# A change to a kernel

A Trainium2 kernel in raw Bass. Each change is traced through the code before it is run; then its result is given, and at the end why.

## The inputs

From the reference program:

~~~python
D_MODEL = 2048
BATCH = 1
SEQ = 256
DEPTH = 1
CTX_LEN = 256
GRID_W = 64
N_MIXERS = 3
MIXER_NA = 0
MIXER_GMLP = 1
MIXER_CONV = 2
NA_HEADS = 16
HEAD_DIM = D_MODEL // NA_HEADS
WIN_H = 8
WIN_W = 16
QROWS = 2
GM_WIDTH = 2 * D_MODEL
GM_GROUPS = 16
GM_GROUP_DIM = GM_WIDTH // GM_GROUPS
GM_CHUNK = 128
FFN_DIM = 5504
N_MOD = 6
EPS = 1e-6
H_A = 8
DQK_A = 128
DV_A = 256
D_A = H_A * DV_A
QK_A = H_A * DQK_A
CHUNK = 64
CONV_K = 4
H_B = 16
D_NOPE = 128
D_ROPE = 64
D_HQK = D_NOPE + D_ROPE
D_VB = 128
D_B = H_B * D_VB
Q_LORA = 512
KV_LORA = 512
Q_BLOCK = 128
ROPE_THETA = 10000.0
NEG_INF = -1e30
SPLIT_SIZES = (QK_A, QK_A, D_A, D_A, H_A, H_A, D_A, Q_LORA, KV_LORA, D_ROPE, D_B, D_MODEL, D_MODEL)
N_IN = sum(SPLIT_SIZES)
_drawn_inputs = setup_inputs
def setup_inputs(seed=0):
    out = dict(first_inputs(seed))
    for name, value in second_inputs(seed + 1).items():
        if name != "x":
            out[name + "_2"] = value
    return out
def setup_inputs(seed=0):
    import zlib
    import numpy as np
    out = dict(_drawn_inputs(seed))
    spreads = {}
    factors = {'norm_mix_g': 8.0,
     'b_ada': 2.739,
     'na_q_g': 8.0,
     'na_k_g': 8.0,
     'na_rpb': 8.0,
     'ffn_conv_b': 8.0,
     'norm_g_2': 8.0,
     'mlstm_norm_g_2': 8.0,
     'q_lat_g_2': 8.0,
     'kv_lat_g_2': 8.0,
     'q_norm_g_2': 8.0,
     'k_norm_g_2': 8.0}
    for name, (base, spread) in spreads.items():
        noise = np.random.default_rng([zlib.crc32(name.encode()), seed]).standard_normal(out[name].shape)
        drawn = base * np.exp(spread * noise) if base else spread * noise
        out[name] = __import__('jax').numpy.asarray(drawn.astype(out[name].dtype))
    for name, factor in factors.items():
        out[name] = (out[name] * factor).astype(out[name].dtype)
    return out
~~~

## The kernel

This version passes the check below. Parts that the changes do not touch are left out, as marked.

~~~python
import numpy as np
import concourse.bass as bass
import concourse.mybir as mybir
F32 = mybir.dt.float32
F32R = mybir.dt.float32r
I32 = mybir.dt.int32
ALU = mybir.AluOpType
ACT = mybir.ActivationFunctionType
AX = mybir.AxisListType.X
T = 256
D = 2048
KC = 16
# ... lines 13 to 15 left out
ADA_W = 1024
NRAW = 5
FIRST = (156, 160, 164, 168, 186, 195, 199, 203)
NCH = 8
AHEAD = ((0, 0, 4, 0, 4, 0, 0, 0), (0, 0, 0, 0, 8, 0, 0, 0)) + 5 * ((0, 0, 8, 0, 0, 0, 0, 0),) + (8 * (0,),)
NSPL = 3
# ... lines 22 to 42 left out
        self.engine, self.seen = engine, {}
    def wait_ge(self, sem, val):
        if val > self.seen.get(id(sem), 0):
            self.seen[id(sem)] = val
            self.engine.wait_ge(sem, val)
class Chain:
    def __init__(self, sem):
        self.sem, self.n = sem, 0
    def up(self):
        self.n += 1
        return 1
def mat_tiles(w, segs, k0=0, nk=KC):
    width = sum(s[1] for s in segs)
    step = max(1, 1024 // width)
# ... lines 57 to 71 left out
    def add(name, g, w, segs, k0=0, nk=KC):
# ... lines 73 to 115 left out
        self.opens, self.closes, self.first, self.last = opens, closes, first, last
# ... lines 117 to 119 left out
        self.of = {(name, g): p for p, (name, g, *_) in enumerate(self.prods)}
# ... lines 121 to 123 left out
        up0 = sum(len(p[4]) for p in self.prods[self.of["up", 0]:self.of["down0", 0]])
# ... lines 125 to 129 left out
        late = [t for n in (3, 4, 2) for half in range(2) for t in ada_tiles(n * D + half * ADA_W)]
        plan += qkv[:20] + weave(qkv[20:], late)
        plan += rest[:n_wo]
        last = [t for c in range(5 * D, 6 * D, ADA_W) for t in ada_tiles(c)]
        up = rest[n_wo:n_wo + up0]
# ... lines 135 to 140 left out
        for at in (self.mat_at, self.ada_at, self.chunk_at):
# ... lines 142 to 145 left out
        self.landed, count, before = [], [0] * slots, [None] * slots
# ... lines 147 to 153 left out
        self.steps, self.at, m, self.tile0 = [], {}, 0, []
# ... lines 155 to 182 left out
        self.side = [[] for _ in self.steps]
        self.order, self.use = {}, {}
# ... lines 185 to 194 left out
    def put(self, where, plus, job, key, phase, uses=0):
        self.side[self.at[where] + plus].append((job, key, phase, uses))
# ... lines 197 to 207 left out
def schedule():
    P = Program()
# ... lines 210 to 212 left out
    for phase in range(3):
        P.put(("norm", 9, 0), 0, "rx", 0, phase)
    def mods(at, ch):
        for phase in range(2):
            for z in "xc":
                P.put(at, 0, "mod", (z, ch), phase)
    at = ("chunk", 7, 0)
    P.put(at, 0, "rows", 0, 0)
    for phase in (3, 4):
        P.put(at, 0, "rx", 0, phase)
    P.put(at, 0, "split_hi", 0, 0)
    for phase in (1, 2):
# ... lines 225 to 234 left out
        last = c == NCH - 1
# ... lines 236 to 253 left out
    at = ("early", NCH - 1, 7)
# ... lines 255 to 259 left out
        nxt, late = (("k", g, 0) if g > 1 else ("q", g + 1, 0)), 7 if g == 2 else 0
# ... lines 261 to 265 left out
        at, plus, to, at_mul = places.get(g, (("v", g, 0), (3, 3, 5, 8, 8), ("v", g, 0), (12, 13) if g == 2 else (11, 13)))
        for phase, n in enumerate(plus):
# ... lines 268 to 271 left out
        after = ("q", g + 1, 0) if g < 7 else ("wo", 0, 0)
        if g > 1:
            P.put(after, 0, "v_out", g, 0)
        plus = ((3, 4, 5, 6, 8, 9, 17, 18, 20, 21), (23, 24, 25, 26, 27, 28, 35, 36, 38, 39))
# ... lines 276 to 285 left out
    for s, step in enumerate(P.steps):
# ... lines 287 to 297 left out
    def turned(name, g, at, plus):
        P.put(at, plus, "turned", (name, g), 0, 1)
        P.put(at, plus + 1, "turned", (name, g), 1)
    def residual(name, nxt, plus, norm):
        for g in range(4):
            at, n = ((name, g + 1, 0), plus) if g < 3 else (nxt, 0 if norm else plus)
# ... lines 304 to 330 stand in the diff
    residual("down1", ("tail2", 0, 0), 0, "h")
    for i in range(8):
        if i < 6:
            turned("xh", i, ("down1", i // 2 + 1, 0), 6 + 3 * (i % 2))
        else:
# ... lines 336 to 342 stand in the diff
    for phase, n in ((0, 0), (1, 4), (2, 5), (5, 7), (6, 9), (3, 12), (4, 13)):
        P.put(("mqk", 0, 0), n, "small", 0, phase, phase in (1, 3))
    for z, nxt in enumerate((("lat", 1, 0), ("small", 0, 0))):
        for phase in range(2):
# ... lines 347 to 355 left out
        after = ("mqk", g + 1, 0) if g < 3 else ("sig", 0, 0)
# ... lines 357 to 362 left out
    after = {x: seq[i + 1] for i, x in enumerate(seq[:-1])}
# ... lines 364 to 366 left out
        nxt = (*after[x], 0)
# ... lines 368 to 394 left out
    for g in range(4):
        nxt = ("wb", g + 1, 0) if g < 3 else ("wout", 0, 0)
        P.put(nxt, 0, "wb_out", g, 0)
        for i in range(2):
            turned("y", 2 * g + i, nxt, 4 + 2 * i)
        P.put(("wout", g + 1, 0) if g < 3 else ("end", 0, 0), 0, "out", g, 0)
    P.count()
# ... lines 402 to 408 stand in the diff
        "lat1_hi", "m_centre", "m_qk", "m_a", "m_e", "m_den", "m_sq", "m_r", "qr_sq", "q_rope",
        "qn_sq", "kn_sq", "q_tok", "k_tok", "l_max", "l_exp", "l_sum", "gated", "ha_hi", "ob_hi",
        "rrow", "m_conv", "mv_ones", "grow", "zeros", "y_part", "y", "y_hi", "xo")
def build(nc, I, out):
    P = schedule()
    plan, steps = P.plan, P.steps
    base = 16512
    def at(name, shape, dt, kb):
        return nc.alloc_sbuf_tensor_at(name, shape, dt, offset=base + int(kb * KB))
    S = {n: nc.alloc_semaphore("s_" + n) for n in SEMS}
# ... lines 419 to 421 left out
    wh = [at(f"wh{i}", [128, 1024], F32R, 20 + 4 * i) for i in range(NSPL)]
    wl = [at(f"wl{i}", [128, 1024], F32R, 32 + 4 * i) for i in range(NSPL)]
    X = at("X", [128, KC, T], F32, 44)
    XT = at("XT", [128, 2, D], F32, 44)
    ada_acc = [at(f"ada_acc{i}", [128, ADA_W], F32, 60 + 4 * i) for i in range(2)]
    AHL = {w: at(f"AHL_{w}", [128, 2, ADA_W], F32R, kb) for w, kb in (("wo", 116), ("down0", 166))}
# ... lines 428 to 430 left out
    used = [68]
    def const(name, shape, dt=F32):
# ... lines 433 to 437 left out
    ident = const("ident", [128, 128])
    ones = const("ones", [128, 128])
    means = const("means", [128, 7])
    sel = const("sel", [128, 2])
# ... lines 442 to 447 left out
    MOD = const("MOD", [128, 6, KC])
# ... lines 449 to 454 left out
    g2 = const("g2", [128, KC])
# ... lines 456 to 468 left out
    RQ = const("RQ", [128, 2, 8])
# ... lines 470 to 472 left out
    xsq = const("xsq", [128, 2, 4])
    xss = const("xss", [128, 2])
    xr = const("xr", [128, 2])
# ... lines 476 to 478 left out
    A1 = const("A1", [128, 2, KC])
# ... lines 480 to 484 left out
    XC = at("XC", [128, KC, T], F32, 140)
# ... lines 486 to 501 left out
    EV = [at(f"EV{i}", [128, 2, T], F32, kb) for i, kb in enumerate((178, 66, 172, 192))]
    padt = at("padt", [120, 2, 128], F32, 192)
    rpbt = at("rpbt", [120, 2, 31], F32, 194)
# ... lines 505 to 513 stand in the diff
    CA = [at(f"CA{i}", [128, 2, T], F32, 154 + 2 * i) for i in range(2)]
    UP = [at(f"UP{i}", [128, 2, T], F32, 158 + 2 * i) for i in range(2)]
    CE = [at(f"CE{i}", [128, T], F32, 162 + i) for i in range(2)]
    HHL = at("HHL", [128, 2, KC, T], F32R, 76)
# ... lines 518 to 549 left out
    RROW = at("RROW", [128, T], F32, 178)
# ... lines 551 to 553 left out
    GA = at("GA", [128, 2, D], F32, 108)
    GB = at("GB", [128, 2, D], F32, 124)
    PG = [nc.alloc_psum_tensor(f"PG{i}", [128, 2, 512], F32) for i in range(2)]
    PS = [nc.alloc_psum_tensor(f"PS{i}", [128, 512], F32) for i in range(NB)]
# ... lines 558 to 565 stand in the diff
        return P.use[job, key, phase] + more
    def emptying(u):
        return S[f"side{u % NB}"]
    def free(u):
        return emptying(u), u // NB + (u % NB < 3)
    def full(u):
        return S["side"], u + 1
    def emptied(u):
        return emptying(u), u // NB + 1 + (u % NB < 3)
    def nth(job, key, phase):
        return P.order[job, key, phase] + 1
    def turn(name, g):
        return g if name == "k" and g < 2 else P.of[name, g] + 1
    def out_sem(name, g):
        return S[f"out{turn(name, g) % 2}"]
# ... lines 581 to 584 left out
    def result(name, g):
        return PG[turn(name, g) % 2]
    def q_result(g):
        return result("q", g)[:, 0, :]
# ... lines 589 to 594 stand in the diff
    def q_squares(g):
        return ESQ[g] if g < 2 else SQ[0]
# ... lines 597 to 611 left out
        return a.rearrange("p (a n) -> p a n", a=2)
    def cols4(a, g):
# ... lines 614 to 630 stand in the diff
        return RX[:, T:2 * T] if z == "c" else RX[:, 0:T]
# ... lines 632 to 643 left out
        for z, dst, src in (("x", X, I["xT"]), ("c", XC, I["ctxT"])):
# ... lines 645 to 670 left out
    def gpsimd(po):
# ... lines 672 to 674 left out
        for dst, src in consts:
# ... lines 676 to 684 left out
        for h in range(16):
# ... lines 686 to 688 left out
            for half in range(2):
                src = bass.AP(pad_dram, (h * 15 + 5 - half) * 128, [[1, 64], [128, 6], [1, 64]])
# ... lines 691 to 696 left out
        w.wait_ge(*product_done("wo", 0))
        po.dma_start(XT[:, :, :], I["x"].rearrange("(j p) d -> p j d", p=128)).then_inc(S["xtload"], 16)
        w.wait_ge(*product_done("wo", 3))
        po.dma_start(GATE["down0"][:, :], I["b_gate"][1:2, :].to_broadcast([128, D])).then_inc(S["gbias"], 16)
# ... lines 701 to 706 stand in the diff
            po.tensor_tensor(CE[b][:, :], CE[b][:, :], CA[b][:, 1, :], ALU.mult).then_inc(S["glu"], 1)
        w.wait_ge(*product_done("small", 0))
        for b in range(2):
            po.memset(MV[b][:, :, :, T:T + 1], 1.0).then_inc(S["mv_ones"], 1)
# ... lines 711 to 729 left out
    def tensor(pe):
# ... lines 731 to 776 left out
        def operands(name, k):
# ... lines 778 to 783 left out
            if name == "wo":
# ... lines 785 to 791 stand in the diff
                return HID[:, 0, k, :], HID[:, 1, k, :]
            if name in ("qr", "qn", "v", "kn", "v2"):
                z = name in ("v2", "kn")
                w.wait_ge(*emptied(use("turned", (f"lat{int(z)}", k // 2), 0)))
# ... lines 796 to 799 left out
            if name == "wb":
                w.wait_ge(*emptied(use("turned", ("ob", k // 2), 0)))
                return WHL[:, 0, k, :], WHL[:, 1, k, :]
            if name == "wout":
                w.wait_ge(*emptied(use("turned", ("y", k // 2), 0)))
# ... lines 805 to 824 stand in the diff
                for j, to in enumerate(dst):
                    end = pe.matmul(to[:, 0:T], lo[:, 128 * j:128 * j + 128], xh, start=False, stop=step.last,
                                    skip_group_check=True)
# ... lines 828 to 846 left out
        def piece(job, key, phase):
# ... lines 848 to 904 left out
            elif (job, phase) == ("k_sum", 0):
                w.wait_ge(S["k_sq"], 2 * key + 2)
                w.wait_ge(*free(u))
                for n in range(4):
                    end = pe.matmul(ps[32 * n:32 * n + 32, 0:T], ones[:, 0:32],
                                    k_squares(key, n // 2)[:, T * (n % 2):T * (n % 2) + T], start=True, stop=True,
                                    skip_group_check=True)
                end.then_inc(S["side"], 1)
            elif (job, phase) == ("k_mul", 0):
# ... lines 914 to 917 left out
                for t in range(2):
                    for n in range(2):
                        end = pe.matmul(ps[:, T * t:T * t + T], SEL[:, 2 * j + t, :], KRL[:, n, :], start=t == 0 and n == 0,
                                        stop=n == 1, skip_group_check=True)
                end.then_inc(S["side"], 1)
# ... lines 923 to 936 stand in the diff
                if phase == 0:
                    w.wait_ge(*out_done("q", g))
                    w.wait_ge(S["k_lo"], h + 1)
                    for t in range(2):
                        w.wait_ge(*free(u + t))
                        to, cols = bank(u + t)[:, :], slice(128 * t, 128 * t + 128)
# ... lines 943 to 953 left out
                elif phase == 8:
                    w.wait_ge(*out_done("v", g))
                    for t in range(2):
                        w.wait_ge(*emptied(use("attn", h, 6, t)))
                    w.wait_ge(*free(u))
                    for kc in range(4):
                        end = pe.matmul(ps[:, 0:256], VB[b][:, kc, 128 * hh:128 * hh + 128], PT[:, kc, :], start=kc == 0,
# ... lines 961 to 967 stand in the diff
                                    start=n == 0, stop=n == 1, skip_group_check=True)
                end.then_inc(S["side"], 1)
# ... lines 970 to 1007 left out
            elif (job, phase) == ("turned", 0):
                name, i = key
                src = turns[name][0]
                if name in ("lat0", "lat1"):
                    w.wait_ge(S["lat_r"], int(name[3]) + 1)
                elif name == "ha":
                    w.wait_ge(S["gated"], P.order["gate", ("silu", i // 2), 1] + 1)
                elif name == "ob":
                    w.wait_ge(S["gated"], P.order["gate", ("out", i // 2), 1] + 1)
# ... lines 1017 to 1036 stand in the diff
                w.wait_ge(S["k_tok" if k_side else "q_tok"], key + 1)
                rope = KRH if k_side else QRR
                for i in range(2):
                    w.wait_ge(*free(u + i))
                    for hh in range(2):
                        for n in range(2):
                            c0 = T * hh + 128 * n
# ... lines 1044 to 1046 left out
                for i in range(2):
                    for n in range(2):
                        c0 = T * i + 128 * n
# ... lines 1050 to 1082 left out
        for s, step in enumerate(steps):
# ... lines 1084 to 1091 left out
    def scalar(ac):
# ... lines 1093 to 1105 left out
        def piece(job, key, phase):
# ... lines 1107 to 1127 left out
            elif (job, phase) == ("ada_red", 2):
# ... lines 1129 to 1134 left out
                ac.activation(AHL["wo" if key < 6 else "down0"][:, 0, :], ada_acc[key % 2][:, :],
                              ACT.Copy).then_inc(S["ada_hi"], 1)
            elif job == "square":
                z, g = key
# ... lines 1139 to 1152 stand in the diff
                w.wait_ge(S["mod_t"], n + 1)
                ac.activation(mod_to(z, ch)[0], MT[n % 6][:, :], ACT.Identity, bias=shift(z, ch)).then_inc(S["mod_hi"], 1)
            elif (job, phase) == ("q_out", 0):
# ... lines 1156 to 1159 left out
                ps = q_result(g).rearrange("p (a n) -> p a n", n=64)
# ... lines 1161 to 1204 left out
            elif job == "attn":
                h, g = key, key // 2
                hh, b = h % 2, g % 2
                for t in range(2):
# ... lines 1209 to 1217 left out
                    elif phase == 7:
# ... lines 1219 to 1222 left out
                        ac.activation(rev(PT, 128 * t, [[1024, 128], [256, 4], [64, 2]]),
                                      bank(u)[:, :].rearrange("p (a c n) -> p a c n", a=4, c=2),
                                      ACT.Copy).then_inc(emptying(u), 1)
                if phase == 9:
                    u = use("attn", h, 8)
                    w.wait_ge(*full(u))
# ... lines 1229 to 1236 stand in the diff
                g, b = key, key % 2
                if g == 0:
                    w.wait_ge(S["convw"], 32)
# ... lines 1240 to 1245 stand in the diff
                                        scale=fcw[:, ch, 1:2])
                end.then_inc(S["centre"], 1)
            elif (job, phase) == ("up_out", 5):
# ... lines 1249 to 1253 left out
            elif (job, phase) == ("up_out", 6):
                g, b = key, key % 2
                if g >= 22:
                    w.wait_ge(*product_done("down0", 3))
                w.wait_ge(S["glu"], g + 1)
                ac.activation(HID[:, 0, g % 22, :], CE[b][:, :], ACT.Copy).then_inc(S["h_hi"], 1)
            elif (job, phase) == ("rope", 0) and key < 2:
# ... lines 1261 to 1269 stand in the diff
                for n in range(2):
                    ac.activation(KR1[:, n, :], bank(u)[:, 64 * n:64 * n + 64], ACT.Square, accum_out=krs[:, n:n + 1])
                ac.activation(KRR[:, :, :], bank(u)[:, 0:128].rearrange("p (a n) -> p a n", a=2),
                              ACT.Copy).then_inc(emptying(u), 1)
# ... lines 1274 to 1291 left out
                end.then_inc(out_sem("lat", key), 1)
# ... lines 1293 to 1412 left out
            elif job == "mla":
# ... lines 1414 to 1431 left out
                elif phase == 8:
# ... lines 1433 to 1435 left out
                    for n in range(2):
                        c0 = 2 * (h % 2) + 1 - n
                        end = ac.activation(OB[:, n, 128 * h:128 * h + 128], bank(u)[:, 128 * n:128 * n + 128], ACT.Copy,
                                            scale=lsum[:, c0:c0 + 1])
                    end.then_inc(emptying(u), 1)
            elif (job, phase) == ("turned", 1):
                (name, i), u = key, use("turned", key, 0)
                dst, gain = turns[name][1], turns[name][3]
                if name == "ha":
                    w.wait_ge(*emptied(use("mla", 15, 7)))
                elif name == "ob":
                    w.wait_ge(*product_done("mixb", 3))
                elif name == "xh":
                    w.wait_ge(*product_done("up", 42))
# ... lines 1450 to 1470 stand in the diff
                    for ch in range(2):
                        end = ac.activation(dst[:, 0, 2 * i + ch, :], bank(u)[:, T * ch:T * ch + T], ACT.Copy,
                                            scale=gain[:, 2 * i + ch:2 * i + ch + 1])
                end.then_inc(S[name + "_hi"], 1)
# ... lines 1475 to 1479 left out
        for s, step in enumerate(steps):
# ... lines 1481 to 1484 left out
    def vector(dv):
# ... lines 1486 to 1514 left out
                    dv.tensor_tensor(wl[n % NSPL][:, 0:x], src, wh[n % NSPL][:, 0:x], ALU.subtract).then_inc(S["lo"], 1)
                front[0] += 1
        def rsqrt(src, n, eps, sem=None, mean=1, to=None):
# ... lines 1518 to 1561 left out
        def piece(job, key, phase):
# ... lines 1563 to 1626 left out
            elif job == "norm":
# ... lines 1628 to 1632 left out
                rsqrt(xss[:, :], 2, 0.0, to=(xr[:, :], S["xr"], n))
            elif job == "presum":
                w.wait_ge(S["xsq"], 4 * P.order["norm", key, 0] + 3)
# ... lines 1636 to 1646 stand in the diff
                if n >= 6:
                    w.wait_ge(S["mod_lo"], n - 5)
                w.wait_ge(S["rx"], 1)
                w.wait_ge(S["gain"], ch // 2 + 1)
                src = (XC if z == "c" else X)[:, ch, :]
# ... lines 1652 to 1654 left out
            elif (job, phase) == ("mod", 1):
                z, ch = key
# ... lines 1657 to 1706 left out
                dv.tensor_tensor(KRL[:, 1, :], KY[:, :], KRL[:, 0, :], ALU.subtract).then_inc(S["k_rl"], 1)
# ... lines 1708 to 1717 left out
                dv.tensor_tensor(KL[g % 2][:, j, :], KBf[g % 2][:, j, :], KH[:, j, :], ALU.subtract).then_inc(S["k_lo"], 1)
# ... lines 1719 to 1751 left out
            elif job == "res":
# ... lines 1753 to 1760 left out
                dv.tensor_tensor(RTMP[:, 0, :], result(name, g)[:, 0, :], gate, ALU.mult).then_inc(c.sem, c.up())
                dv.tensor_tensor(RTMP[:, 1, :], result(name, g)[:, 1, :], gate, ALU.mult).then_inc(out_sem(name, g), 1)
                for j in range(2):
                    w.wait_ge(*((c.sem, c.n) if j == 0 else out_done(name, g)))
# ... lines 1765 to 1771 stand in the diff
                g, b, z = key, key % 2, phase - 3
                ch, u, dst = g + 43 * z, UP[b][:, z, :], CA[b][:, z, :]
# ... lines 1774 to 1786 left out
            elif (job, phase) == ("rope", 0):
# ... lines 1788 to 1819 left out
                src = ang_
                for part in TURN:
# ... lines 1822 to 1824 left out
                    src = t_
# ... lines 1826 to 1828 left out
                dv.tensor_scalar(t_, t_, -3.1415925, None, ALU.max).then_inc(S["rope"], 1)
# ... lines 1830 to 1836 stand in the diff
                w.wait_ge(c.sem, c.n)
                dv.tensor_scalar(gates[:, 0, :], gates[:, 0, :], gb[:, 0:1], None, ALU.add)
                dv.tensor_scalar(gates[:, 1, :], gates[:, 1, :], gb[:, 1:2], None,
                                 ALU.add).then_inc(out_sem("small", 0), 1)
# ... lines 1841 to 1877 left out
            elif (job, phase) == ("lat", 1):
                w.wait_ge(S["lat_sq"], key + 1)
                y = rsqrt(lss[:, 2 * key:2 * key + 2], 2, EPS, mean=512)
                dv.tensor_tensor(LTMP[:, :, :], LTMP[:, :, :], y.unsqueeze(2).to_broadcast([128, 2, 512]),
                                 ALU.mult).then_inc(S["lat_r"], 1)
# ... lines 1883 to 1889 stand in the diff
                dv.tensor_tensor(MU[b][:, :, :], result("mqk", g)[:, :, :].rearrange("p a (c n) -> p (a c) n", c=2),
                                 RROW[:, :].unsqueeze(1).to_broadcast([128, 4, T]), ALU.mult).then_inc(out_sem("mqk", g), 1)
            elif job == "m_conv" and 1 <= phase <= 2:
                g, b = key, key % 2
                pair = (2 * phase - 2, 2 * phase - 1)
                for k in (2, 1, 0):
                    d, before = 3 - k, c.n
                    for n, j in enumerate(pair):
                        ch = 8 * (j // 2) + 2 * g + j % 2
# ... lines 1899 to 1990 left out
            elif job == "mla":
# ... lines 1992 to 2009 left out
                elif phase == 4:
                    w.wait_ge(S["l_exp"], h + 1)
                    if h >= 2:
                        w.wait_ge(*emptied(use("mla", h - 2, 7)))
                    c0 = 2 * (h % 2)
                    dv.reciprocal(lsum[:, c0:c0 + 2], s1[:, 10:12]).then_inc(S["l_sum"], 1)
# ... lines 2016 to 2039 stand in the diff
                        end = dv.scalar_tensor_tensor(out=dst[:, 1, k, :], in0=src, scalar=gain[:, k:k + 1],
                                                      in1=dst[:, 0, k, :], op0=ALU.mult, op1=ALU.subtract)
                if gain is None:
# ... lines 2043 to 2081 left out
            dv.tensor_scalar(g, g, n ** -0.5, None, ALU.mult).then_inc(S["scales"], 1)
        for s, step in enumerate(steps):
# ... lines 2084 to 2148 left out
~~~

## The check

Each version is built for the chip and then run in the instruction-level simulator with its race detector on. The run must end, and the outputs must be finite and agree with the reference within bounds. A version can fail by a data race, a semaphore race, a deadlock, NaN or inf, wrong values, a read of memory that it has not written, or a refusal by the build. The simulator fills memory that was never written with NaN and refuses most reads of bytes that still belong to an earlier tile.

## Change 1, to the kernel above

~~~diff
--- before.py
+++ after.py
@@ -304,27 +304,29 @@
             P.put(at, n, "res", (name, g), 0)
             if norm:
                 late = 2 if norm == "h" else 0
-                P.put(("lat", 0, 0) if norm == "h" and g == 3 else at, n + late, "square", (norm, g), 0)
+                last = ("lat", 0, 0) if norm == "h" else ("up", 0, 0)
+                P.put(last if g == 3 else at, n + late, "square", (norm, g), 0)
                 if g == 2:
                     P.put(at, n + late + 3, "presum", norm, 0)
-    def normed(z, at, nxt):
-        P.put(at, 0, "warm", z, 0)
-        P.put(at, 0, "norm", z, 0)
-        for i in range(3):
-            P.put(at, 0, "scale", (z, i), 0)
-        for i, n in enumerate((-1, -1, -1, 0, 2, 4, 6, 8)):
-            where, plus = (at, 0) if n < 0 else (nxt, n)
-            P.put(where, plus, "turned", ("x" + z, i), 0, 2 if i == 0 else 1)
-            P.put(where, plus, "turned", ("x" + z, i), 1)
-            if i < 5:
-                P.put(where, plus, "scale", (z, i + 3), 0)
     residual("wo", ("tail", 0, 0), 8, "f")
     P.put(("wo", 2, 8), 0, "gain", "f", 0)
-    normed("f", ("tail", 0, 0), ("up", 0, 0))
+    for phase in range(2):
+        P.put(("wo", 2, 9), 0, "shift_f", 0, phase)
+    for i, (where, plus) in enumerate(((("wo", 2, 0), 10), (("wo", 2, 0), 12), (("wo", 3, 0), 0), (("wo", 3, 0), 2),
+                                       (("wo", 3, 0), 11), (("wo", 3, 0), 13), (("up", 0, 0), 3), (("up", 0, 0), 5))):
+        turned("xf", i, where, plus)
+    P.put(("up", 0, 0), 1, "norm", "f", 0)
+    for phase in range(2):
+        P.put(("up", 0, 0), 4 + phase, "rrow", "f", phase, phase == 0)
+    fin = [P.at["up", 0, 6 + 10 * k // 12] if k < 12 else P.at["up", 2, k - 12] for k in range(KC)]
+    for k in range(KC):
+        P.side[fin[k]] += [("fin", k, phase, 0) for phase in range(2)]
+    for k in range(KC):
+        P.side[fin[k] + 1].append(("fin", k, 2, 0))
     for g in range(43):
         nxt = ("down0", 0, 0) if g == 21 else ("down1", 0, 0) if g == 42 else ("up", max(g + 1, 2), 0)
         for phase in range(2):
-            P.put(("up", g if g > 1 else 0, KC - 1), 0, "up_out", g, phase)
+            P.put(("up", g if g > 1 else 0, KC - 1 - (g == 0)), 0, "up_out", g, phase)
         for phase, n in ((2, 0), (3, 1), (4, 2), (5, 8), (6, 12), (7, 14)):
             P.put(nxt, n + (g == 1), "up_out", g, phase)
     residual("down0", ("up", 22, 0), 1, None)
@@ -336,7 +338,7 @@
             turned("xh", i, ("lat", 0, 0), 2 * i - 10)
     P.put(("lat", 0, 12), 0, "norm", "h", 0)
     for phase in range(2):
-        P.put(("lat", 1, 4), phase, "rrow", 0, phase, phase == 0)
+        P.put(("lat", 1, 4), phase, "rrow", "h", phase, phase == 0)
     P.put(("down0", 0, 14), 0, "rope", 0, 0)
     P.put(("down0", 1, 14), 0, "rope", 1, 0)
     P.put(("down0", 2, 14), 0, "rope", 2, 0)
@@ -402,7 +404,7 @@
     return P
 SEMS = ("energy", "energy_row", "energy_sq", "rx", "rx_col", "rx_row", "early", "v_pe", "v_sum", "ada_sel", "ada_hi", "ada_lo", "cond", "const", "xload0", "xload1", "xload2", "xload3", "cload0", "cload1", "cload2", "cload3", "pad", "bias0", "bias1", "convw", "pos", "stored", "silu_c", "hi", "lo", "used",
         "ada_pe", "ada_dv", "ada_row", "side", "side0", "side1", "side2", "side3", "out0", "out1",
-        "dve", "act", "pool", "xtload", "gbias", "res", "xsq", "xr", "scaled0", "scaled1", "xf_hi", "xh_hi", "xlo", "sel", "k_r", "k_rh", "k_rl", "q_hi", "k_hi", "k_lo", "mod_t", "mod_hi", "mod_lo", "gain", "scales", "maxed", "exped", "weighed",
+        "dve", "act", "pool", "xtload", "gbias", "res", "xsq", "xr", "xf_hi", "xh_hi", "up0", "sh_hi", "sh_lo", "fin_p", "fin_d", "fin_hi", "fin_lo", "sel", "k_r", "k_rh", "k_rl", "q_hi", "k_hi", "k_lo", "mod_t", "mod_hi", "mod_lo", "gain", "scales", "maxed", "exped", "weighed",
         "o_hi", "biased", "masked", "l_mask", "q_sq", "k_sq", "rq",
         "centre", "gated_f", "glu", "u_hi", "conv", "h_hi", "h_lo",
         "rope", "tables", "kr_raw", "kr_tok", "kr_rot", "gate_a", "gate_b", "gate_d", "lat_sq", "lat_r", "lat0_hi",
@@ -505,9 +507,14 @@
     GATE = {"wo": at("G1", [128, D], F32, 108), "down0": at("G2", [128, D], F32, 192)}
     GATE["down1"] = GATE["down0"]
     RTMP = at("RTMP", [128, 2, 512], F32, 182)
-    HN = {"f": at("HNF", [128, 2, D], F32, 124), "h": at("HNH", [128, 2, D], F32, 166)}
-    MTF = [at(f"MTF{i}", [128, 2, T], F32, 186 + 2 * i) for i in range(2)]
+    XSQ = {"f": at("XSQF", [128, 2, 512], F32, 134), "h": at("XSQH", [128, 2, 512], F32, 166)}
+    HS = at("HS", [128, KC, T + 2], F32R, 116)
+    UL = [at(f"UL{k}", [128, T], F32R, (172 if k < 10 else 176 if k < 12 else 128) + k) for k in range(KC)]
+    RROWF = at("RROWF", [128, T], F32, 189)
+    WS = [at(f"WS{i}", [128, 2], F32, 190 + i / 8) for i in range(2)]
+    MTU = [at(f"MTU{i}", [128, T], F32, 144 + i) for i in range(4)]
     FHL = at("FHL", [128, KC, 2, T], F32R, 76)
+    XA = at("XA", [128, KC, 2, T], F32, 76)
     HID = at("HID", [128, 2, 22, T], F32R, 108)
     fcw = at("fcw", [128, 86, 3], F32, 152)
     fcb = at("fcb", [128, 86], F32, 153.25)
@@ -558,8 +565,7 @@
     PX = PS[3]
     pad_dram = nc.dram_tensor("pad_rpb", [16 * 15 * 128 + 256], F32)
     def xready(z, k):
-        u = use("turned", ("x" + z, k // 2), 0)
-        return emptied(u + k) if z == "f" and k < 2 else emptied(u)
+        return emptied(use("turned", ("x" + z, k // 2), 0))
     def bank(u):
         return PS[u % NB]
     def use(job, key, phase, more=0):
@@ -589,6 +595,8 @@
     def product_done(name, g):
         if name == "k" and g < 2:
             return S["early"], g + 1
+        if (name, g) == ("up", 0):
+            return S["up0"], 1
         return S["used"], P.done(name, g)
     def v_full(c, j):
         return (S["v_pe"], 3 * c + j + 1) if j < 3 else (S["used"], 2 * c + 2)
@@ -614,17 +622,17 @@
         return a[:, :, 512 * g:512 * g + 512]
     turns = {"lat0": (LTMP, LAT[:, 0, :, :, :], "lat0", glat[:, 0, :]), "lat1": (LTMP, LAT[:, 1, :, :, :], "lat1", glat[:, 1, :]),
              "ha": (HA, VHL, "ha", mg), "ob": (OB, WHL, "ob", None), "y": (GA, VHL, "y", None),
-             "xf": (HN["f"], FHL[:, :, :, :].rearrange("p k a t -> p a k t"), "f", A1[:, 0, :]), "xh": (XT, HHL, "h", g2)}
+             "xf": (XT, None, "f", A1[:, 0, :]), "xh": (XT, HHL, "h", g2)}
     def rev(tile, off, dims):
         return bass.AP(tile, off + 63, dims + [[-1, 64]])
     def raw_of(i):
         t = plan[i]
         return raw[P.slot[i]][:, 0:t[3] * sum(s[1] for s in t[4])]
-    def weights(step):
+    def weights(step, c=None):
         t = P.prods[step.p][4][step.m - P.tile0[step.p]]
         n = sum(s[1] for s in t[4])
-        m = step.m % NSPL
-        return (x[m][:, step.c * n:step.c * n + n] for x in (wh, wl))
+        m, c = step.m % NSPL, step.c if c is None else c
+        return (x[m][:, c * n:c * n + n] for x in (wh, wl))
     def norm_source(z, j):
         return (XC if z == "c" else X)[:, 4 * j:4 * j + 4, :]
     def rx(z):
@@ -701,6 +709,12 @@
         po.dma_start(posi[:, :], I["positions"]).then_inc(S["pos"], 16)
         po.dma_start(fcw[:, :, :], I["ffn_cw"]).then_inc(S["convw"], 16)
         po.dma_start(fcb[:, :], I["ffn_cb"]).then_inc(S["convw"], 16)
+        w.wait_ge(*emptied(use("rrow", "f", 0)))
+        for k in range(0, KC, 2):
+            w.wait_ge(*xready("f", k))
+            if k >= 4:
+                w.wait_ge(S["fin_lo"], k - 3)
+            po.tensor_tensor(MTU[k % 4][:, :], XA[:, k, 1, :], RROWF[:, :], ALU.mult).then_inc(S["fin_p"], 1)
         for g in range(43):
             b = g % 2
             w.wait_ge(S["gated_f"], g + 1)
@@ -785,7 +799,7 @@
                 w.wait_ge(*emptied(use("attn", k, 8)))
                 return OHL[:, 0, k, :], OHL[:, 1, k, :]
             if name == "up":
-                w.wait_ge(*xready("f", k))
+                w.wait_ge(S["fin_lo"], k + 1)
                 return FHL[:, k, 0, :], FHL[:, k, 1, :]
             if name in ("down0", "down1"):
                 w.wait_ge(S["h_lo"], k + 22 * (name == "down1") + 1)
@@ -805,20 +819,43 @@
                 return VHL[:, 0, k, :], VHL[:, 1, k, :]
             w.wait_ge(*xready("h", k))
             return HHL[:, 0, k, :], HHL[:, 1, k, :]
+        def first_up(step):
+            t = turn("up", 0)
+            if step.opens:
+                w.wait_ge(S["lo"], step.m + 1)
+            if step.k < 2:
+                w.wait_ge(S["sh_lo"], 1)
+                w.wait_ge(S[f"out{(t + step.k) % 2}"], (t + step.k) // 2)
+            if step.k in (0, 1, KC - 2, KC - 1):
+                todo = [(step.k - step.c + c, c, j) for c in range(2) for j in (step.c, step.c + 2)]
+            else:
+                todo = [(step.k, step.c, j) for j in range(4)]
+            for k, c, j in todo:
+                w.wait_ge(*xready("f", k))
+                hi, lo = (x[:, 128 * j:128 * j + 128] for x in weights(step, c))
+                to = PG[(t + j % 2) % 2][:, j // 2, :]
+                pe.matmul(to[:, 0:T + 2], hi, HS[:, k, :], start=k == 0, stop=False, skip_group_check=True)
+                pe.matmul(to[:, 0:T], hi, UL[k][:, :], start=False, stop=False, skip_group_check=True)
+                end = pe.matmul(to[:, 0:T + 2], lo, HS[:, k, :], start=False, stop=k == KC - 1, skip_group_check=True)
+            if step.k == KC - 2:
+                end.then_inc(S["up0"], 1)
+            if step.closes:
+                end.then_inc(S["used"], 1)
         def product(step):
             name, g, k0, nk, tiles = P.prods[step.p]
+            if (name, g) == ("up", 0):
+                first_up(step)
+                return
             t = turn(name, g)
             ps = PG[t % 2]
             if step.opens:
                 w.wait_ge(S["lo"], step.m + 1)
             if step.first:
                 w.wait_ge(S[f"out{t % 2}"], t // 2)
-                if (name, g) == ("up", 0):
-                    w.wait_ge(S[f"out{(t + 1) % 2}"], (t + 1) // 2)
             xh, xl = operands(name, step.k)
             hi, lo = weights(step)
             if name == "up":
-                dst = [PG[(t + j % 2) % 2][:, j // 2, :] if g == 0 else ps[:, j, :] for j in range(hi.shape[1] // 128)]
+                dst = [ps[:, j, :] for j in range(hi.shape[1] // 128)]
                 for j, to in enumerate(dst):
                     pe.matmul(to, hi[:, 128 * j:128 * j + 128], flat(FHL[:, step.k, :, :]), start=step.first, stop=False,
                               skip_group_check=True)
@@ -923,14 +960,6 @@
             elif job == "warm" and key == "s":
                 for n in range(16):
                     pe.matmul(PX[:, 0:128], ones[:, :], ones[:, :], start=True, stop=True)
-            elif job == "warm":
-                p = P.of["up" if key == "f" else "lat", 0]
-                t = p + 1
-                m = P.tile0[p]
-                w.wait_ge(S["lo"], m + 1)
-                w.wait_ge(S[f"out{t % 2}"], t // 2)
-                for n in range(28):
-                    pe.matmul(PG[t % 2][:, 0, :], wh[m % NSPL][:, 0:128], wh[m % NSPL][:, 0:512], start=True, stop=True)
             elif job == "attn":
                 h, g = key, key // 2
                 hh, b = h % 2, g % 2
@@ -961,7 +990,7 @@
                                         stop=kc == 3)
                     end.then_inc(S["side"], 1)
             elif (job, phase) == ("rrow", 0):
-                w.wait_ge(S["xr"], nth("norm", "h", 0))
+                w.wait_ge(S["xr"], nth("norm", key, 0))
                 w.wait_ge(*free(u))
                 for n in range(2):
                     end = pe.matmul(ps[:, 128 * n:128 * n + 128], per_token(n).to_broadcast([128, 128]), ident[:, :],
@@ -1017,20 +1046,14 @@
                 elif name == "xh":
                     w.wait_ge(S["res"], 2 * P.order["res", ("down1", i // 2), 0] + 2)
                 elif name == "xf":
-                    for n in range(2):
-                        w.wait_ge(S[f"scaled{n}"], nth("scale", (name[1], i), 0))
+                    w.wait_ge(S["res"], 2 * P.order["res", ("wo", i // 2), 0] + 2)
                 else:
                     w.wait_ge(S["y"], 2 * (i // 2) + 2)
                 w.wait_ge(*free(u))
-                apart = name == "xf" and i == 0
                 for ch in range(2):
-                    if apart and ch:
-                        end.then_inc(S["side"], 1)
-                        w.wait_ge(*free(u + 1))
-                    v, o = (u + ch, 0) if apart else (u, T * ch)
                     for n in range(2):
-                        c0 = 128 * (2 * i + ch)
-                        end = pe.transpose(bank(v)[:, o + 128 * n:o + 128 * n + 128], src[:, n, c0:c0 + 128], ident[:, :])
+                        c0, o = 128 * (2 * i + ch), T * ch
+                        end = pe.transpose(bank(u)[:, o + 128 * n:o + 128 * n + 128], src[:, n, c0:c0 + 128], ident[:, :])
                 end.then_inc(S["side"], 1)
             elif (job, phase) in (("qn_out", 2), ("kn_out", 2)):
                 k_side = job == "kn_out"
@@ -1139,14 +1162,17 @@
                 n = P.order["res", ("wo" if z == "f" else "down1", g), 0]
                 for j in range(2):
                     w.wait_ge(S["res"], 2 * n + j + 1)
-                    end = ac.activation(cols4(HN[z], g)[:, j, :], cols4(XT, g)[:, j, :], ACT.Square,
+                    end = ac.activation(XSQ[z][:, j, :], cols4(XT, g)[:, j, :], ACT.Square,
                                         accum_out=xsq[:, j, g:g + 1])
                 end.then_inc(S["xsq"], 1)
-            elif job == "scale":
-                z, i = key
-                w.wait_ge(S["xr"], nth("norm", z, 0))
-                ac.activation(HN[z][:, 0, T * i:T * i + T], XT[:, 0, T * i:T * i + T], ACT.Copy,
-                              scale=xr[:, 0:1]).then_inc(S["scaled0"], 1)
+            elif (job, phase) == ("shift_f", 0):
+                w.wait_ge(S["gain"], NCH + 1)
+                w.wait_ge(*full(use("ada_red", 5, 0, 1)))
+                ac.activation(HS[:, :, T:T + 1], MOD[:, 3, :].unsqueeze(2), ACT.Copy).then_inc(S["sh_hi"], 1)
+            elif (job, phase) == ("fin", 1):
+                w.wait_ge(*((S["fin_d"], key // 2 + 1) if key % 2 else (S["fin_p"], key // 2 + 1)))
+                ac.activation(FHL[:, key, 0, :], MTU[key % 4][:, :], ACT.Identity,
+                              bias=MOD[:, 3, key:key + 1]).then_inc(S["fin_hi"], 1)
             elif (job, phase) == ("mod", 0):
                 z, ch = key
                 n = P.order[job, key, 0]
@@ -1229,8 +1255,9 @@
                     ac.activation(OHL[:, 0, h, :], bank(u)[:, 0:256], ACT.Copy).then_inc(S["o_hi"], 1)
             elif (job, phase) == ("up_out", 0):
                 g, b = key, key % 2
-                if g >= 2:
-                    w.wait_ge(S["conv"], g - 1)
+                if g < 2:
+                    return
+                w.wait_ge(S["conv"], g - 1)
                 w.wait_ge(*product_done("up", g))
                 ac.activation(UP[b][:, :, :], result("up", g)[:, :, 0:T], ACT.Copy).then_inc(S["u_hi"], 1)
             elif (job, phase) == ("up_out", 2):
@@ -1240,6 +1267,11 @@
                 if g >= 2:
                     w.wait_ge(S["glu"], g - 1)
                 w.wait_ge(*out_done("up", g))
+                if g < 2:
+                    for z in range(2):
+                        ac.activation(UP[b][:, z, :], UP[b][:, z, :], ACT.Identity,
+                                      bias=WS[b][:, z:z + 1]).then_inc(c.sem, c.up())
+                    w.wait_ge(c.sem, c.n)
                 for z in range(2):
                     ch = g + 43 * z
                     end = ac.activation(CA[b][:, z, :], UP[b][:, z, :], ACT.Identity, bias=fcb[:, ch:ch + 1],
@@ -1261,9 +1293,9 @@
                 w.wait_ge(S["rope"], 2 * key + 1)
                 ac.activation(CSN[key][:, :, :], turn_[:, :, :], ACT.Sin).then_inc(S["rope"], 1)
             elif (job, phase) == ("rrow", 1):
-                u = use("rrow", 0, 0)
+                u = use("rrow", key, 0)
                 w.wait_ge(*full(u))
-                ac.activation(RROW[:, :], bank(u)[:, 0:T], ACT.Copy).then_inc(emptying(u), 1)
+                ac.activation((RROWF if key == "f" else RROW)[:, :], bank(u)[:, 0:T], ACT.Copy).then_inc(emptying(u), 1)
             elif (job, phase) == ("small", 2):
                 u = use("small", 0, 1)
                 w.wait_ge(*full(u))
@@ -1450,21 +1482,10 @@
                 elif name == "y":
                     w.wait_ge(*product_done("wa", 3))
                 w.wait_ge(*full(u))
-                if name == "xf" and i == 0:
-                    w.wait_ge(S["gain"], NCH + 1)
-                    for k in range(2):
-                        w.wait_ge(*full(u + k))
-                        end = ac.activation(dst[:, 0, k, :], bank(u + k)[:, 0:T], ACT.Identity, scale=gain[:, k:k + 1],
-                                            bias=MOD[:, 3, k:k + 1])
-                        if k == 0:
-                            end.then_inc(S["xlo"], 1)
-                elif name == "xf":
-                    if i >= 2:
-                        w.wait_ge(*emptied(use("turned", ("xf", i - 2), 0, int(i == 2))))
-                    for n, to in enumerate((dst[:, 0, 2 * i, :], dst[:, 0, 2 * i + 1, :], MTF[i % 2][:, 0, :])):
-                        k = 2 * i + n % 2
-                        end = ac.activation(to, bank(u)[:, T * (n % 2):T * (n % 2) + T], ACT.Identity,
-                                            scale=gain[:, k:k + 1], bias=MOD[:, 3, k:k + 1])
+                if name == "xf":
+                    for ch in range(2):
+                        k = 2 * i + ch
+                        end = ac.activation(HS[:, k, 0:T], bank(u)[:, T * ch:T * ch + T], ACT.Copy, scale=gain[:, k:k + 1])
                 elif gain is None:
                     end = ac.activation(dst[:, 0, 2 * i:2 * i + 2, :], two(bank(u)[:, :]), ACT.Copy)
                 else:
@@ -1636,11 +1657,20 @@
                 dv.tensor_reduce(xss[:, :], xsq[:, :, 0:3], AX, ALU.add).then_inc(c.sem, c.up())
                 w.wait_ge(c.sem, c.n)
                 dv.tensor_scalar(xss[:, :], xss[:, :], 1.0 / D, EPS, ALU.mult, ALU.add).then_inc(c.sem, c.up())
-            elif job == "scale":
-                z, i = key
-                w.wait_ge(S["xr"], nth("norm", z, 0))
-                dv.tensor_scalar(HN[z][:, 1, T * i:T * i + T], XT[:, 1, T * i:T * i + T], xr[:, 1:2], None,
-                                 ALU.mult).then_inc(S["scaled1"], 1)
+            elif (job, phase) == ("shift_f", 1):
+                w.wait_ge(S["sh_hi"], 1)
+                dv.tensor_tensor(HS[:, :, T + 1:T + 2], MOD[:, 3, :].unsqueeze(2), HS[:, :, T:T + 1],
+                                 ALU.subtract).then_inc(S["sh_lo"], 1)
+            elif (job, phase) == ("fin", 0) and key % 2:
+                w.wait_ge(*emptied(use("rrow", "f", 0)))
+                w.wait_ge(*xready("f", key))
+                if key >= 4:
+                    w.wait_ge(S["fin_lo"], key - 3)
+                dv.tensor_tensor(MTU[key % 4][:, :], XA[:, key, 1, :], RROWF[:, :], ALU.mult).then_inc(S["fin_d"], 1)
+            elif (job, phase) == ("fin", 2):
+                w.wait_ge(S["fin_hi"], key + 1)
+                dv.scalar_tensor_tensor(out=FHL[:, key, 1, :], in0=MTU[key % 4][:, :], scalar=MOD[:, 3, key:key + 1],
+                                        in1=FHL[:, key, 0, :], op0=ALU.add, op1=ALU.subtract).then_inc(S["fin_lo"], 1)
             elif (job, phase) == ("mod", 0):
                 z, ch = key
                 n = P.order[job, key, 0]
@@ -1765,7 +1795,13 @@
                     dv.tensor_tensor(x[:, j, :], RTMP[:, j, :], x[:, j, :], ALU.add).then_inc(S["res"], 1)
             elif (job, phase) == ("up_out", 1):
                 g, b = key, key % 2
-                w.wait_ge(S["u_hi"], g + 1)
+                if g < 2:
+                    w.wait_ge(*product_done("up", g))
+                    dv.tensor_reduce(WS[b][:, :], result("up", g)[:, :, T:T + 2], AX, ALU.add)
+                    dv.tensor_tensor(UP[b][:, :, :], result("up", g)[:, :, 0:T],
+                                     RROWF[:, :].unsqueeze(1).to_broadcast([128, 2, T]), ALU.mult).then_inc(out_sem("up", g), 1)
+                    return
+                w.wait_ge(S["u_hi"], g - 1)
                 dv.tensor_tensor(UP[b][:, :, :], result("up", g)[:, :, T:2 * T], UP[b][:, :, :],
                                  ALU.add).then_inc(out_sem("up", g), 1)
             elif job == "up_out" and phase in (3, 4):
@@ -1830,7 +1866,7 @@
             elif (job, phase) == ("small", 0):
                 ps = result("small", 0)
                 w.wait_ge(*product_done("small", 0))
-                w.wait_ge(*emptied(use("rrow", 0, 0)))
+                w.wait_ge(*emptied(use("rrow", "h", 0)))
                 dv.tensor_tensor(KRF[:, :], ps[0:64, 0, 0:T], RROW[0:64, :], ALU.mult).then_inc(S["kr_raw"], 1)
                 dv.tensor_tensor(gates[:, 0, :], ps[64:72, 0, 0:T], RROW[64:72, :], ALU.mult)
                 dv.tensor_tensor(gates[:, 1, :], ps[96:104, 0, 0:T], RROW[96:104, :], ALU.mult).then_inc(c.sem, c.up())
@@ -1883,7 +1919,7 @@
             elif (job, phase) == ("m_conv", 6):
                 g, b = key, key % 2
                 w.wait_ge(*product_done("mqk", g))
-                w.wait_ge(*emptied(use("rrow", 0, 0)))
+                w.wait_ge(*emptied(use("rrow", "h", 0)))
                 w.wait_ge(*full(use("ada_red", 7, 0, 1)))
                 if g >= 2:
                     w.wait_ge(S["m_centre"], 4 * g - 4)
@@ -2016,24 +2052,19 @@
             elif (job, phase) == ("turned", 1):
                 (name, i), u = key, use("turned", key, 0)
                 _, dst, _, gain = turns[name]
-                if name == "xf" and i == 0:
-                    for k in range(2):
-                        w.wait_ge(*((S["xlo"], 1) if k == 0 else (S[name + "_hi"], 1)))
-                        dv.tensor_scalar(MTF[0][:, k, :], bank(u + k)[:, 0:T], gain[:, k:k + 1], MOD[:, 3, k:k + 1],
-                                         ALU.mult, ALU.add).then_inc(c.sem, c.up())
-                        w.wait_ge(c.sem, c.n)
-                        dv.tensor_tensor(dst[:, 1, k, :], MTF[0][:, k, :], dst[:, 0, k, :],
-                                         ALU.subtract).then_inc(emptying(u + k), 1)
+                if name == "xf":
+                    w.wait_ge(S["xf_hi"], i + 1)
+                    for ch in range(2):
+                        k = 2 * i + ch
+                        dv.tensor_scalar(XA[:, k, 1, :], bank(u)[:, T * ch:T * ch + T], gain[:, k:k + 1], None,
+                                         ALU.mult).then_inc(c.sem, c.up())
+                    w.wait_ge(c.sem, c.n)
+                    for ch in range(2):
+                        k = 2 * i + ch
+                        end = dv.tensor_tensor(UL[k][:, :], XA[:, k, 1, :], HS[:, k, 0:T], ALU.subtract)
+                    end.then_inc(emptying(u), 1)
                     return
                 w.wait_ge(S[name + "_hi"], i + 1)
-                if name == "xf":
-                    k = 2 * i + 1
-                    dv.tensor_scalar(MTF[i % 2][:, 1, :], bank(u)[:, T:2 * T], gain[:, k:k + 1], MOD[:, 3, k:k + 1], ALU.mult,
-                                     ALU.add).then_inc(c.sem, c.up())
-                    w.wait_ge(c.sem, c.n)
-                    dv.tensor_tensor(dst[:, 1, 2 * i:2 * i + 2, :], MTF[i % 2][:, :, :], dst[:, 0, 2 * i:2 * i + 2, :],
-                                     ALU.subtract).then_inc(emptying(u), 1)
-                    return
                 for ch in range(2):
                     k, src = 2 * i + ch, bank(u)[:, T * ch:T * ch + T]
                     if gain is not None:
~~~

### Trace

1. Hunks in order.
- Schedule: "square" ("f",3) moves to ("up",0,0). `normed` goes, with its "warm" and "scale" jobs. New jobs are "shift_f", "rrow" "f" and "fin" phases 0 to 2; the eight `turned("xf")` are placed anew. "up_out" 0 phases 0 and 1 move one step earlier.
- The "rrow" key 0 becomes "h".
- SEMS: scaled0/1 and xlo go; up0, sh_hi, sh_lo, fin_p, fin_d, fin_hi and fin_lo come.
- SBUF: XSQ (134, 166), HS F32R [128,16,258] at 116, UL[k] F32R, RROWF 189, WS 190, MTU 144 to 147, XA F32 at 76 over FHL.
- `xready` is simplified; `product_done("up",0)` is `up0 >= 1`; "xf" transposes XT; `weights` takes `c`.
- GpSimd writes MTU for even k.
- PE: "up" operands wait on `fin_lo`; `first_up` is new; "warm" is removed; the "xf" transposes wait on `res`.
- ACT: XSQ, "shift_f" 0, "fin" 1, a bias pass on UP for g<2, RROWF, HS writes.
- DVE: "shift_f" 1, "fin" 0 and 2, the WS reduce and UP scale, XA and UL writes.

2. Address map in KiB per partition.
- HS is 16×258×4 = 16512 B = 16.125 KiB, so 116 to 132.125.
- XSQF is 134 to 138.
- UL k=0..9 is 172 to 182, k=10,11 is 186 to 188, k=12..15 is 140 to 144.
- MTU is 144 to 148, RROWF 189 to 190, WS 190 and 190.125. RTMP is 182 to 186.

The new tensors are disjoint from one another. Three overlaps with older tensors exist: HS with `AHL["wo"]` (116 to 124), HS with HID (108 to 152), and XA with FHL.

3. Does the first HS write meet `AHL["wo"]`? HS[:, k, T] sits at 116 KiB + k×1032 + 1024 B, inside AHL for k ≤ 6. ACT writes AHL hi in "ada_red" 2, and PE reads it. "shift_f" 0 waits on `full(use("ada_red", 5, 0, 1))`, a PE count on `side` for key 5, the last key that uses "wo". The later HS[:, k, 0:T] writes follow on the same ACT queue behind that wait, and DVE's write of column T+1 in "shift_f" 1 waits on `sh_hi`. Which matmuls that count covers is in lines left out.

The removed `w.wait_ge(S["gain"], NCH + 1)` of the "xf" i=0 block reappears in "shift_f" 0. That job is placed at ("wo",2,9), before the first "xf" evacuation at ("wo",2,0)+11, so the gain read is covered on ACT. DVE inherits it through `xf_hi`.

4. XA writes at 76 to 108. DVE "turned" waits on `xf_hi >= i+1`, then `full(u)` through ACT, then the transpose, which waits on `res >= 2*order+2`. For i=0 that is the residual of ("wo",0), placed in ("wo",1), while wo products 2 and 3 still read OHL. XA[:, k, 1, :] occupies 76+2k+1. Whether OHL lies in 76 to 108 cannot be told, since its allocation is left out.

GATE["wo"] (108 to 116) is untouched. GATE["down0"] at 192 is above WS.

5. `first_up` by hand, with two k per weight tile, c = 0, 1.
- step.k=0, c=0: todo = (0,0,0), (0,0,2), (1,1,0), (1,1,2). All go to PG[t%2], banks 0 and 1. The wait is `out{t%2} >= t//2`.
- step.k=1: j = 1, 3 go to PG[(t+1)%2], with the wait `(t+1)//2`.
- k=2..13 do all four j.
- step.k=14: k=14,15 for j=0,2, then `up0`. This completes group 0.
- step.k=15: j=1,3, then `used`.

Each bank receives one `start=True` at k=0 over columns 0:258, and each later matmul accumulates. 258 ≤ 512 fits one bank. The Trainium skill, TensorE page, states that matmuls finish in program order, so `up0` on the last one covers PG[t%2]. Step 15 writes only the other tensor. HS[:, k] begins at k×1032 B, which is 4-byte aligned.

6. Mathematics. HS[:, k, 0:T] holds hi(x·gain), UL holds the remainder, and columns T and T+1 hold hi and lo of the shift. PSUM 0:T is W·(x·gain), and columns T and T+1 sum to W·shift. UP = r·W(x·gain) + WS, which matches the normalised form. For g ≥ 2, "fin" builds FHL = split(XA·RROWF + shift), which also matches.

7. "fin" buffers.
- MTU[k%4] is rewritten after `fin_lo >= k-3`, which is fin 2 of k-4. Fin 2 follows ACT's read through `fin_hi`.
- Fin 2 overwrites the bytes of XA[:, k, 1, :]. Their readers are the UL subtract (covered by `xready`) and fin 0, ordered through fin_p or fin_d, then fin_hi.
- Counts: key 0 needs `fin_p >= 1`, key 7 needs `fin_d >= 4`, key 15 needs `fin_d >= 8`. Each is reached.
- On DVE, fin 2 of k-4 is queued before fin 0 of k, so no cycle forms.
- The GpSimd operands are all SBUF and fp32.
- HID writes over HS and MTU: "up_out" 6 for g=0 waits on `glu >= 1`, and GpSimd issues glu only after its eight MTU ops. HID[:,0,0] is at 108, clear of both. HID[:,0,8] at 116 and HID[:,1,14] at 144 are written after products 8 and 14, which come after `fin_lo >= 16`.

8. `u_hi`. ACT now increments it only for g ≥ 2: g=2 gives 1 and g=42 gives 41. DVE waits on `g - 1`, so the counts agree. For g<2, DVE "up_out" 1 does not wait on RROWF itself, but fin 0 of key 1 stands earlier on the DVE queue with `emptied(use("rrow","f",0))`.

9. WS. The two DVE lines are:
- `dv.tensor_reduce(WS[b][:, :], ..., AX, ALU.add)`, with no increment;
- `dv.tensor_tensor(UP[b]...).then_inc(out_sem("up", g), 1)`.

ACT reads WS as a bias after `out_done("up", g)`. The reduce precedes the incrementing op on the same queue. The Trainium skill, PSUM page, calls the VectorE queue strict FIFO and says an engine-attached increment fires on completion. Its same-engine warning concerns a read by the next op, and the multiply does not read WS. The order rests on that one increment. ACT's in-place UP pass is closed by `c.sem` before the CA reads. The binding of `c` in `scalar` is left out.

10. XSQ reuse. XSQ["f"][:, j, :] is now written for every g, where HN had disjoint columns per g. ACT writes it four times. Square g+1 waits only on `S["res"]`. Does `res` for g+1 carry the completion of square g?
- DVE's "res" waits on its own chain and its own `out_done` increment in the printed lines; its first waits are left out.
- Other ACT increments lie between the squares. Square ("f",0) is at ("wo",1)+8, square ("f",1) at ("wo",2)+8, and square ("f",2) at ("wo",3)+8.
- The two writes are on one in-order engine, the data is never read, and the rewrite comes a full product later.

The exposure is a write after a write on ACT with no semaphore of its own. The Trainium skill does not say whether the detector reports that.

11. Dtype aliasing. DVE reads F32R HS as an input and writes F32R UL. XA is read as F32 under its own name after DVE writes it under that name. FHL halves are written by fin 1 and 2 before PE reads them behind `fin_lo`. RROWF, WS and MTU each have a writer before the first read.

12. Weighing. No printed line gives a certain fault: counts, PSUM flags and arithmetic agree in steps 5 to 8. The possible faults, ranked:
- the early XA, UL and HS writes during wo, over bytes whose earlier owners are left out (step 4);
- the XSQ rewrite on ACT (step 10);
- WS riding on the next op's increment (step 9).

The riskiest printed access is the HS write over `AHL["wo"]`, closed by `w.wait_ge(*full(use("ada_red", 5, 0, 1)))`. The forecast is a pass, with a data race as the alternative.

Verdict before the run: it passes the check (chance of passing: 62 in 100).

### Result

The version passed the check.

## Why change 1 passed

A near version failed with a data race:

~~~text
PsumBankConflict: PSUM bank conflict (core 0): DVE READ(PS0) and the earlier Activation READ(PS0) both use PSUM bank 4, partitions 0-31, and nothing orders them: the earlier instruction is Activation instruction #370 and engine DVE is only synchronized with Activation instructions through #368.
Prior Instruction I-15745 : ACT Activation out=[dt.float32r@HS_171_set+258:[[4128, 128], [1, 256]]] in=[dt.float32@PS0_set+256:[[512, 128], [1, 256]], 0, dt.float32@A1_118_set+1:[[32, 128], [1, 1]], 0] func=ActivationFunctionType.Copy  update:S[s_xf_hi]++1
[cut]
~~~

From that version to this one:

~~~diff
--- before.py
+++ after.py
@@ -2054,5 +2054,5 @@
                 _, dst, _, gain = turns[name]
                 if name == "xf":
-                    w.wait_ge(*full(u))
+                    w.wait_ge(S["xf_hi"], i + 1)
                     for ch in range(2):
                         k = 2 * i + ch
@@ -2060,5 +2060,4 @@
                                          ALU.mult).then_inc(c.sem, c.up())
                     w.wait_ge(c.sem, c.n)
-                    w.wait_ge(S["xf_hi"], i + 1)
                     for ch in range(2):
                         k = 2 * i + ch
~~~

The tightest spot is the "xf" evacuation, where two engines read one PSUM bank. ACT copies `bank(u)[:, T * ch:T * ch + T]` into HS for ch = 0, 1, and DVE scales the same two slices into XA. The rule comes from the Trainium skill, PSUM page: two engines must not touch one bank × quadrant at once, read against read included, whatever the columns.

The line that keeps it is DVE's `w.wait_ge(S["xf_hi"], i + 1)`, placed before the first `tensor_scalar` from the bank. ACT raises `xf_hi` on its second copy, after its own `full(u)` wait, so this one wait puts DVE behind both the transposes and ACT's reads.

The near version waited on `full(u)` first and on `xf_hi` only before the UL subtract. That ordered DVE behind PE and guarded the read of HS, but left ACT's bank reads unordered. The message matches. I-15745 reads `PS0_set+256` (ch = 1), writes `HS_171_set+258` (k = 1, so i = 0) and increments `s_xf_hi`. It is Activation #370, while DVE is synchronized only through #368. The DVE read of PS0 is likely one of the XA `tensor_scalar` lines.

By the PSUM page, such an overlap on trn2 raises `PSUM_COLLISION` and can return wrong data. Neither version was run on a chip.

The trace in hindsight. The forecast was right. Its reasons missed the main risk: step 4 cites `xf_hi >= i+1` only for the XA writes, no step tests ACT and DVE reading one bank, and step 12 ranks HS over `AHL["wo"]` riskiest.

Step 2 is false: "Three overlaps with older tensors exist". More are printed: UL[0] and UL[1] lie in `AHL["down0"]` (166 to 174) and EV[2], UL[6] lies on RROW (178), and XSQF, UL[12..15] and MTU lie in HID (108 to 152).

Step 7 skips HID[:, 1, 0] at 130, inside HS. Step 10's "the rewrite comes a full product later" overstates the last gap: square ("f",2) stands at ("wo",3,0)+8 and square ("f",3) already at ("up",0,0).

Steps 3, 4 and 9 rested on left-out lines. The pass settles the doubts of steps 4, 9 and 10 for the simulator only.

To carry over. When a change has ScalarE and VectorE both evacuate one PSUM bank × quadrant, check that the second engine is ordered behind the first engine's reads, as here by a wait on the first engine's completion increment, before its own first read there. A shared wait on the PE's `full(u)` does not order the two readers.
